# A change to a kernel

A Trainium2 kernel in Tile for eight cores. Each change is traced through the code before it is run; then its result is given, and at the end why.

## The inputs

From the reference program:

~~~python
D_MODEL = 1024
BATCH = 1
SEQ = 1024
DEPTH = 1
N_HEADS = 8
N_KV_HEADS = 2
HEAD_DIM = 64
GQA_GROUP = N_HEADS // N_KV_HEADS
ATTN_DIM = N_HEADS * HEAD_DIM
KV_DIM = N_KV_HEADS * HEAD_DIM
WINDOW = 128
ATTN_BLOCK = 128
ROT_DIM = HEAD_DIM // 4
ROPE_THETA = 500000.0
CONV_DIM = D_MODEL // 2
CONV_WIDTH = 3
SPLIT_SIZES = (ATTN_DIM, KV_DIM, KV_DIM, CONV_DIM, CONV_DIM, CONV_DIM, D_MODEL, D_MODEL)
PROJ_WIDTH = sum(SPLIT_SIZES)
SPLIT_POINTS = tuple(int(v) for v in np.cumsum(SPLIT_SIZES)[:-1])
N_GROUPS = 4
EXPERTS_PER_GROUP = 8
N_EXPERTS = N_GROUPS * EXPERTS_PER_GROUP
TOP_K = 2
D_FF_EXPERT = D_MODEL // 4
MOE_BLOCK = 128
NORM_EPS = 1e-6
MASK_VALUE = -1e30
kernel_name = "hybrid_swa_shortconv_hiermoe_encoder"
_drawn_inputs = setup_float32
def setup_float32(seed: int = 0) -> dict:
    key = jax.random.key(0)
    ks = jax.random.split(key, 20)
    f32 = jnp.float32
    def nrm(k, shape, fan_in):
        return jax.random.normal(k, shape, f32) * (fan_in ** -0.5)
    def gain(k, shape):
        return 1.0 + 0.02 * jax.random.normal(k, shape, f32)
    return {
        "x": jax.random.normal(ks[0], (BATCH, SEQ, D_MODEL), f32),
        "norm1_g": gain(ks[1], (DEPTH, D_MODEL)),
        "w_in": nrm(ks[2], (DEPTH, D_MODEL, PROJ_WIDTH), D_MODEL),
        "q_norm_g": gain(ks[3], (DEPTH, HEAD_DIM)),
        "k_norm_g": gain(ks[4], (DEPTH, HEAD_DIM)),
        "attn_sink": 0.5 * jax.random.normal(ks[5], (DEPTH, N_HEADS), f32),
        "conv_w": nrm(ks[6], (DEPTH, CONV_WIDTH, CONV_DIM), CONV_WIDTH),
        "conv_b": 0.02 * jax.random.normal(ks[7], (DEPTH, CONV_DIM), f32),
        "w_attn_proj": nrm(ks[8], (DEPTH, ATTN_DIM, D_MODEL), ATTN_DIM),
        "w_conv_proj": nrm(ks[9], (DEPTH, CONV_DIM, D_MODEL), CONV_DIM),
        "w_out": nrm(ks[10], (DEPTH, D_MODEL, D_MODEL), D_MODEL),
        "norm2_g": gain(ks[11], (DEPTH, D_MODEL)),
        "w_router_group": nrm(ks[12], (DEPTH, D_MODEL, N_GROUPS), D_MODEL),
        "b_router_group": 0.01 * jax.random.normal(ks[13], (DEPTH, N_GROUPS), f32),
        "w_router_expert": nrm(ks[14], (DEPTH, D_MODEL, N_EXPERTS), D_MODEL),
        "b_router_expert": 0.01 * jax.random.normal(ks[15], (DEPTH, N_EXPERTS), f32),
        "w_gate_e": nrm(ks[16], (DEPTH, N_EXPERTS, D_MODEL, D_FF_EXPERT), D_MODEL),
        "w_up_e": nrm(ks[17], (DEPTH, N_EXPERTS, D_MODEL, D_FF_EXPERT), D_MODEL),
        "w_down_e": nrm(ks[18], (DEPTH, N_EXPERTS, D_FF_EXPERT, D_MODEL), D_FF_EXPERT),
    }
def setup_float32(seed=0):
    import zlib
    import numpy as np
    out = dict(_drawn_inputs(seed))
    spreads = {}
    factors = {'q_norm_g': 7.428,
     'k_norm_g': 8.0,
     'attn_sink': 8.0,
     'conv_b': 3.126,
     'b_router_group': 7.681,
     'b_router_expert': 5.079}
    for name, (base, spread) in spreads.items():
        noise = np.random.default_rng([zlib.crc32(name.encode()), seed]).standard_normal(out[name].shape)
        drawn = base * np.exp(spread * noise) if base else spread * noise
        out[name] = __import__('jax').numpy.asarray(drawn.astype(out[name].dtype))
    for name, factor in factors.items():
        out[name] = (out[name] * factor).astype(out[name].dtype)
    return out
def setup_inputs():
    return {k: jnp.asarray(v).astype(jnp.bfloat16) for k, v in setup_float32(0).items()}
~~~

## The kernel

This version passes the check below. Parts that the changes do not touch are left out, as marked.

~~~python
import numpy as np
import ml_dtypes
import concourse.bass as bass
from concourse import mybir
from concourse.libnrt import ArmIdentity
from concourse.kernels.custom_comms.operand import get_peer_info
BF = mybir.dt.bfloat16
F32 = mybir.dt.float32
U32 = mybir.dt.uint32
I32 = mybir.dt.int32
ACT = mybir.ActivationFunctionType
OP = mybir.AluOpType
AX = mybir.AxisListType
G8 = [list(range(8))]
CAP = 20
CMAIN = 16
CEX = CAP - CMAIN
NEG = -1.0e30
PIECES = ((0, 256), (256, 512), (512, 768), (768, 1024))
def input_shard_spec():
    return {}
def _tables():
    bf = ml_dtypes.bfloat16
    half = 8
    inv = (500000.0 ** (-np.arange(0, 16, 2, dtype=np.float32) / np.float32(16))).astype(np.float32)
    rope = np.zeros((8, 128, 2, 16), np.float32)
    mask = np.zeros((8, 128, 256), np.float32)
    i = np.arange(128)[:, None]
    j = np.arange(128)[None, :]
    edge = np.ones((8, 128, 2), np.float32)
    for c in range(8):
        pos = (c * 128 + np.arange(128)).astype(np.float32)
        ang = pos[:, None] * inv[None, :]
        co, si = np.cos(ang), np.sin(ang)
        rope[c, :, 0, :half] = co
        rope[c, :, 0, half:] = co
        rope[c, :, 1, :half] = -si
        rope[c, :, 1, half:] = si
        mask[c, :, 0:128] = np.where(j >= i, 0.0, NEG)
        mask[c, :, 128:256] = np.where(j <= i, 0.0, NEG)
        if c == 0:
            mask[c, :, 0:128] = NEG
            edge[c, :, 0] = 0.0
        if c == 7:
            mask[c, :, 128:256] = NEG
            edge[c, :, 1] = 0.0
    ident = np.broadcast_to(np.eye(128, dtype=np.float32), (8, 128, 128))
    upper = np.broadcast_to((i < j).astype(np.float32), (8, 128, 128))
    iota = np.broadcast_to(np.arange(32, dtype=np.float32), (8, 128, 32))
    slot = np.broadcast_to(np.arange(CAP, dtype=np.float32) - 128.0, (8, 128, CAP))
    cb = np.concatenate([mask, ident, upper, iota, slot, edge], axis=2).astype(bf)
    return rope.reshape(8, 128, 32), cb
def kernel(tc, ins, outs):
    nc = tc.nc
    x = ins["x"]
    w_in = ins["w_in"]
    out = outs[0]
    rope_np, cb_np = _tables()
    rope_d = nc.inline_tensor(rope_np, name="rope_tab")
    cb_d = nc.inline_tensor(cb_np, name="const_tab")
    CBW = cb_np.shape[2]
    pid = nc.sync.partition_id()
    with (
        tc.sbuf_pool(name="const", bufs=1) as cp,
        tc.sbuf_pool(name="wexp", bufs=1) as wp,
    ):
        cbt = cp.tile([128, CBW], BF, name="cbt")
        ropet = cp.tile([128, 2, 16], F32, name="ropet")
        x_own = cp.tile([128, 1024], BF, name="x_own")
        mask = cbt[:, 0:256]
        ident = cbt[:, 256:384]
        upper = cbt[:, 384:512]
        iota32 = cbt[:, 512:544]
        slots = cbt[:, 544:544 + CAP]
        edge = cbt[:, 544 + CAP:546 + CAP]
        rows = cp.tile([32, 128], BF, name="rows")
        vec = cp.tile([1, 136], BF, name="vec")
        vec2 = cp.tile([1, 40], BF, name="vec2")
        zz = cp.tile([128, 512], BF, name="zz")
        ones = cp.tile([1, 128], BF, name="ones")
        prm = cp.tile([128, 32], F32, name="prm")
        bc = cp.tile([128, 176], F32, name="bc")
        wr = cp.tile([128, 8, 40], BF, name="wr")
        wrg = cp.tile([128, 8, 40], BF, name="wrg")
        mhalf = cp.tile([128, 16], F32, name="mhalf")
        x1 = cp.tile([128, 1024], F32, name="x1")
        h2s = cp.tile([128, 1024], BF, name="h2s")
        ms2 = cp.tile([128, 2], F32, name="ms2")
        rs2 = cp.tile([128, 1], F32, name="rs2")
        L = cp.tile([128, 40], F32, name="L")
        onec = cp.tile([128, 1], BF, name="onec")
        wge, wue, wde = [], [], []
        chain = []
        def wload(out_, in_):
            d = nc.sync.dma_start(out=out_, in_=in_)
            if len(chain) >= 3:
                tc.add_manual_dep(d.ins, chain[-3].ins.name, mybir.DependencyInfo(mybir.DependencyClass.Sync, mybir.DependencyReason.DATA), reason="few loads in flight")
            chain.append(d)
        def load_expert(t, nm_, e):
            ge = nc.sync.snap(pid * 4 + e)
            wload(t[:], ins[nm_][0, bass.ds(ge, 1), :, :].rearrange("o (k p) n -> p (o k) n", p=128))
        for e in range(3):
            wge.append(wp.tile([128, 8, 256], BF, name=f"wge{e}"))
            wue.append(wp.tile([128, 8, 256], BF, name=f"wue{e}"))
        wap = wp.tile([128, 4, 1024], BF, name="wap")
        wcp = wp.tile([128, 4, 1024], BF, name="wcp")
        wout = wp.tile([128, 8, 1024], BF, name="wout")
        FA = [wp.tile([128, 8, hi - lo], BF, name=f"FA{lo}") for lo, hi in PIECES]
        PA = {ArmIdentity(k, n=128).logical: ArmIdentity(k, n=128).pa for k in range(128)}
        def incs(src, dst):
            return bin(get_peer_info(src, dst).peer_dma_mask).count("1")
        nc.gpsimd.memset(zz[:], 0.0)
# ... lines 113 to 117 left out
        act0 = cp.tile([128, 1], F32, name="act0")
        nc.scalar.activation(out=act0[:], in_=mhalf[:, 0:1], func=ACT.Tanh)
        with tc.sbuf_pool(name="pa", bufs=1) as ap, tc.psum_pool(name="ps", bufs=8) as pp:
            def bank(name, dtype=F32, n=512):
                return pp.tile([128, n], dtype, name=name, tag="bank")
            wq = ap.tile([128, 8, 512], BF, name="wq")
            wkv = ap.tile([128, 8, 256], BF, name="wkv")
            wcc = ap.tile([128, 8, 512], BF, name="wcc")
            wcx = ap.tile([128, 8, 512], BF, name="wcx")
            wcb = ap.tile([128, 8, 512], BF, name="wcb")
            wg4 = [ap.tile([128, 8, 512], BF, name=f"wg{n}") for n in range(4)]
            KV = [ap.tile([128, 640], BF, name=f"KV{b}") for b in range(3)]
            UE = [ap.tile([128, 4], F32, name=f"UE{b}") for b in range(2)]
            UR = [ap.tile([128, 4], F32, name=f"UR{b}") for b in range(2)]
# ... lines 132 to 140 left out
            def wload_cols(t, c0, n):
                src = w_in[0, :, c0:c0 + n].rearrange("(k p) n -> p k n", p=128)
                for kk in range(2):
                    wload(t[:, kk * 4:kk * 4 + 4, :], src[:, kk * 4:kk * 4 + 4, :])
            kvsrc = w_in[0, :, 512:768].rearrange("(k p) n -> p k n", p=128)
            nc.sync.dma_start(out=wkv[:, 0:4, :], in_=kvsrc[:, 0:4, :])
            nc.sync.dma_start(out=x_own[:], in_=x[0, bass.ds(pid * 128, 128), :])
            nc.sync.dma_start(out=cbt[:], in_=cb_d[bass.ds(pid, 1), :, :].rearrange("o p f -> (o p) f"))
            nc.sync.dma_start(out=ropet[:].rearrange("p a d -> p (a d)"), in_=rope_d[bass.ds(pid, 1), :, :].rearrange("o p f -> (o p) f"))
            nc.sync.dma_start(out=wkv[:, 4:8, :], in_=kvsrc[:, 4:8, :])
            wload_cols(wq, 0, 512)
            wload_cols(wcc, 1280, 512)
            wload_cols(wcx, 1792, 512)
            wload_cols(wcb, 768, 512)
            wload_cols(wg4[0], 2304, 512)
            wload_cols(wg4[1], 3328, 512)
# ... lines 157 to 174 left out
            def dummy(n):
                for _ in range(n):
                    nc.tensor.matmul(wm_ps[:], lhsT=zz[:, 0:128], rhs=zz[:], start=True, stop=True)
            dummy(9)
            hT = ap.tile([128, 8, 128], BF, name="hT")
            hL = ap.tile([128, 8, 128], BF, name="hL")
            junk = ap.tile([128, 1024], BF, name="junk")
            ms = ap.tile([128, 2], F32, name="ms")
            rs = ap.tile([128, 1], F32, name="rs")
            dg = ap.tile([128, 128], BF, name="dg")
            nc.scalar.activation(out=junk[:, 0:512], in_=x_own[:, 0:512], func=ACT.Square, scale=1.0 / 32, accum_out=ms[:, 0:1])
            nc.vector.scalar_tensor_tensor(out=junk[:, 512:1024], in0=x_own[:, 512:1024], scalar=1.0 / 1024, in1=x_own[:, 512:1024], op0=OP.mult, op1=OP.mult, accum_out=ms[:, 1:2])
            nc.vector.scalar_tensor_tensor(out=ms[:, 0:1], in0=ms[:, 0:1], scalar=1e-6, in1=ms[:, 1:2], op0=OP.add, op1=OP.add)
            nc.gpsimd.tensor_tensor(out=rs[:], in0=ms[:, 0:1], in1=mhalf[:, 0:1], op=OP.pow)
            nc.gpsimd.memset(FA[0][:], 0.0)
            pr_ps = bank("pr_ps", BF, 1024)
            nc.tensor.transpose(pr_ps[:, 0:32], rows[:], ident[0:32, 0:32])
            dummy(3)
            nc.vector.tensor_copy(out=prm[:], in_=pr_ps[:, 0:32])
# ... lines 194 to 202 left out
            nc.tensor.matmul(bc_ps[:, 0:136], lhsT=ones[:], rhs=vec[:], start=True, stop=True)
            nc.vector.tensor_tensor(out=hT[:, 0:4, :], in0=hps[0][:].rearrange("p (k t) -> p k t", k=4), in1=g1[:, 0:4].unsqueeze(2).to_broadcast([128, 4, 128]), op=OP.mult)
            for k in range(4, 8):
                nc.scalar.activation(out=hT[:, k, :], in_=hps[1][:, (k - 4) * 128:(k - 3) * 128], func=ACT.Copy, scale=g1[:, k:k + 1])
            for k in range(8):
                nc.vector.scalar_tensor_tensor(out=hL[:, k, :], in0=hps[k // 4][:, (k % 4) * 128:(k % 4 + 1) * 128], scalar=g1[:, k:k + 1], in1=hT[:, k, :], op0=OP.mult, op1=OP.subtract)
            nc.vector.tensor_copy(out=bc[:, 0:136], in_=bc_ps[:, 0:136])
            gq = bc[:, 0:64]
            gk = bc[:, 64:128]
            kgt = cp.tile([128, 64], F32, name="kgt")
            qtab = cp.tile([128, 2, 16], F32, name="qtab")
            nsink = cp.tile([128, 8], F32, name="nsink")
            nc.vector.tensor_scalar(kgt[:, 0:16], gk[:, 0:16], 8.0, None, OP.mult)
            nc.vector.scalar_tensor_tensor(out=kgt[:, 16:64], in0=gk[:, 16:64], scalar=8.0, in1=gq[:, 16:64], op0=OP.mult, op1=OP.mult)
            nc.vector.tensor_tensor(out=qtab[:, 0, :], in0=ropet[:, 0], in1=gq[:, 0:16], op=OP.mult)
            nc.vector.tensor_tensor(out=qtab[:, 1, 0:8], in0=ropet[:, 1, 0:8], in1=gq[:, 8:16], op=OP.mult)
            nc.vector.tensor_tensor(out=qtab[:, 1, 8:16], in0=ropet[:, 1, 8:16], in1=gq[:, 0:8], op=OP.mult)
            nc.vector.tensor_scalar(nsink[:], sink, -1.0, None, OP.mult)
            qhl = ap.tile([128, 8, 2, 64], BF, name="qhl")
            khl = ap.tile([128, 2, 2, 2, 64], BF, name="khl")
            kv_ps = bank("kv_ps")
            for k in range(8):
                nc.tensor.matmul(kv_ps[:, 0:256], lhsT=hT[:, k, :], rhs=wkv[:, k, :], start=(k == 0), stop=False)
            q_ps = bank("q_ps")
            for k in range(8):
                nc.tensor.matmul(q_ps[:], lhsT=hT[:, k, :], rhs=wq[:, k, :], start=(k == 0), stop=(k == 7))
                if k == 3:
                    for j in range(8):
                        nc.tensor.matmul(kv_ps[:, 0:128], lhsT=hL[:, j, :], rhs=wkv[:, j, 0:128], start=False, stop=(j == 7))
            def rope(dst, src, tab, n, nm):
                t1 = ap.tile([128, n, 16], F32, name="t1" + nm)
                t2 = ap.tile([128, n, 16], F32, name="t2" + nm)
                nc.vector.tensor_tensor(out=t2[:, :, 0:8], in0=src[:, :, 8:16], in1=tab[:, 1, 0:8].unsqueeze(1).to_broadcast([128, n, 8]), op=OP.mult)
                nc.vector.tensor_tensor(out=t2[:, :, 8:16], in0=src[:, :, 0:8], in1=tab[:, 1, 8:16].unsqueeze(1).to_broadcast([128, n, 8]), op=OP.mult)
                nc.vector.tensor_tensor(out=t1[:], in0=src[:, :, 0:16], in1=tab[:, 0].unsqueeze(1).to_broadcast([128, n, 16]), op=OP.mult)
                nc.vector.tensor_tensor(out=dst, in0=t1[:], in1=t2[:], op=OP.add)
            exch = tc.collective(replica_groups=G8, shared_outs=[KV[0][:], KV[2][:], UR[0][:], UR[1][:]], sems=2, alternate_barrier_sems=True)
            cx_ = exch.__enter__()
            def arms():
                for arm in tc.SwitchCoreId([mybir.EngineType.Pool], n=128):
                    r = arm.logical % 8
                    base = arm.logical - r
                    yield arm.pa, PA[base + (r + 1) % 8], PA[base + (r + 7) % 8]
            def send(me, dst, out_, in_, sem):
                pi = get_peer_info(me, dst)
                cx_.remote_dma(out_, in_, remote_sem=sem, pid=pi.peer_pid, routing_id=pi.peer_routing_id, dma_engine_mask=pi.peer_dma_mask)
            k3 = kv_ps[:, 0:128].rearrange("p (h d) -> p h d", h=2)
            sqk = ap.tile([128, 2, 64], F32, name="sqk")
            ssk = ap.tile([128, 2], F32, name="ssk")
            rk = ap.tile([128, 2], F32, name="rk")
            kn = ap.tile([128, 2, 64], F32, name="kn")
            nc.scalar.activation(out=sqk[:], in_=k3, func=ACT.Square)
            nc.scalar.copy(out=KV[1][:, 512:640], in_=kv_ps[:, 128:256])
            nc.vector.tensor_tensor(out=kn[:], in0=k3, in1=kgt[:].unsqueeze(1).to_broadcast([128, 2, 64]), op=OP.mult)
            nc.vector.tensor_reduce(out=ssk[:], in_=sqk[:], axis=AX.X, op=OP.add)
            nc.vector.tensor_scalar(ssk[:], ssk[:], 64e-6, None, OP.add)
            nc.gpsimd.tensor_tensor(out=rk[:], in0=ssk[:], in1=mhalf[:, 0:2], op=OP.pow)
            rope(kn[:, :, 0:16], kn, ropet, 2, "k")
            nc.vector.tensor_tensor(out=sqk[:], in0=kn[:], in1=rk[:].unsqueeze(2).to_broadcast([128, 2, 64]), op=OP.mult)
            nc.scalar.copy(out=khl[:, 0], in_=sqk[:].unsqueeze(2).to_broadcast([128, 2, 2, 64]))
            nc.vector.tensor_tensor(out=khl[:, 1], in0=sqk[:].unsqueeze(2).to_broadcast([128, 2, 2, 64]), in1=khl[:, 0], op=OP.subtract)
            cc_ps = bank("cc_ps")
            def chan(ps, w, j):
                for k in range(8):
                    nc.tensor.matmul(ps[:, j * 128:(j + 1) * 128], lhsT=w[:, k, j * 128:(j + 1) * 128], rhs=hT[:, k, :], start=(k == 0), stop=(k == 7))
            chan(cc_ps, wcc, 0)
            chan(cc_ps, wcc, 1)
            kt_ps = bank("kt_ps", BF, 1024)
            for z in range(2):
                for h in range(2):
                    nc.tensor.transpose(kt_ps[:, (2 * z + h) * 128:(2 * z + h + 1) * 128], khl[:, z, h, :, :], ident)
            nc.vector.tensor_copy(out=KV[1][:, 0:512], in_=kt_ps[:, 0:512])
            for me, nxt, prv in arms():
                send(me, nxt, KV[0][:], KV[1][:], cx_.sems[0])
                send(me, prv, KV[2][:], KV[1][:], cx_.sems[0])
            for j in range(2, 4):
                chan(cc_ps, wcc, j)
            q3 = q_ps[:].rearrange("p (h d) -> p h d", h=8)
            qr = ap.tile([128, 8, 16], F32, name="qr")
            sqq = ap.tile([128, 8, 64], F32, name="sqq")
            ssq = ap.tile([128, 8], F32, name="ssq")
            nrq = ap.tile([128, 8], F32, name="nrq")
            rq = ap.tile([128, 8], F32, name="rq")
            nc.scalar.copy(out=qhl[:, :, 0, 16:64], in_=q3[:, :, 16:64])
            rope(qr[:], q3, qtab, 8, "q")
            nc.scalar.copy(out=qhl[:, :, 0, 0:16], in_=qr[:])
            nc.vector.tensor_tensor(out=qhl[:, :, 1, 16:64], in0=q3[:, :, 16:64], in1=qhl[:, :, 0, 16:64], op=OP.subtract)
            nc.vector.tensor_tensor(out=qhl[:, :, 1, 0:16], in0=qr[:], in1=qhl[:, :, 0, 0:16], op=OP.subtract)
            nc.scalar.activation(out=sqq[:], in_=q3, func=ACT.Square)
            nc.vector.tensor_reduce(out=ssq[:], in_=sqq[:], axis=AX.X, op=OP.add)
            nc.vector.tensor_scalar(ssq[:], ssq[:], 64e-6, None, OP.add)
            nc.gpsimd.tensor_tensor(out=rq[:], in0=ssq[:], in1=mhalf[:, 0:8], op=OP.pow)
            for me, nxt, prv in arms():
                cx_.wait_inc(cx_.sems[0], incs(nxt, me) + incs(prv, me), acquire=[KV[0][:], KV[2][:]])
            qT = ap.tile([128, 8, 128], BF, name="qT")
            qt_ps = bank("qt_ps", BF, 1024)
            for h in range(8):
                nc.tensor.transpose(qt_ps[:, h * 128:(h + 1) * 128], qhl[:, h, :, :], ident)
            nc.scalar.copy(out=qT[:, 0:4].rearrange("p h t -> p (h t)"), in_=qt_ps[:, 0:512])
            nc.vector.tensor_copy(out=qT[:, 4:8].rearrange("p h t -> p (h t)"), in_=qt_ps[:, 512:1024])
            nc.vector.tensor_scalar(nrq[:], rq[:], -1.0, None, OP.mult)
            cT = ap.tile([128, 4, 128], BF, name="cT")
            u = ap.tile([128, 4, 130], F32, name="u", tag="m00")
            cv = ap.tile([128, 4, 128], F32, name="cv", tag="m11")
            cxs = ap.tile([128, 512], F32, name="cxs", tag="m01")
            cx_ps = bank("cx_ps")
            for j in range(4):
                chan(cx_ps, wcx, j)
            nc.scalar.copy(out=cxs[:], in_=cx_ps[:])
            nc.vector.tensor_tensor(out=u[:, :, 1:129], in0=cc_ps[:].rearrange("p (j t) -> p j t", j=4), in1=cxs[:].rearrange("p (j t) -> p j t", j=4), op=OP.mult)
            nc.vector.tensor_copy(out=UE[0][:], in_=u[:, :, 1])
            nc.vector.tensor_copy(out=UE[1][:], in_=u[:, :, 128])
            for me, nxt, prv in arms():
                send(me, nxt, UR[0][:], UE[1][:], cx_.sems[1])
                send(me, prv, UR[1][:], UE[0][:], cx_.sems[1])
                cx_.wait_inc(cx_.sems[1], incs(nxt, me) + incs(prv, me), acquire=[UR[0][:], UR[1][:]])
            exch.__exit__(None, None, None)
            for n in range(1, len(PIECES)):
                nc.gpsimd.memset(FA[n][:], 0.0)
            mx = ap.tile([128, 8], F32, name="mx")
            nm = ap.tile([128, 8], F32, name="nm")
            sm = ap.tile([128, 8], F32, name="sm")
            pr = ap.tile([128, 8, 384], BF, name="pr")
            pT = ap.tile([128, 8, 384], BF, name="pT")
            gps = {}
            ths = {}
            def gate_cols(i, d):
                if d == 0:
                    gps[i] = bank(f"g_ps{i}")
                for k in range(8):
                    nc.tensor.matmul(gps[i][:, d * 128:(d + 1) * 128], lhsT=wg4[i][:, k, d * 128:(d + 1) * 128], rhs=hT[:, k, :], start=(k == 0), stop=(k == 7))
            def tanh(i):
                ths[i] = ap.tile([128, 512], F32, name=f"th{i}")
                nc.scalar.activation(out=ths[i][:], in_=gps[i][:], func=ACT.Tanh, scale=0.5)
            def scores(h):
                s_ps = bank(f"s_ps{h}")
                for b in (1, 0, 2):
                    sb = slice(b * 128, (b + 1) * 128)
                    for z in range(2):
                        c0 = (2 * z + h // 4) * 128
                        nc.tensor.matmul(s_ps[:, sb], lhsT=qT[:, h, :], rhs=KV[b][:, c0:c0 + 128], start=(z == 0), stop=(z == 1 and b == 1))
                    if b != 1:
                        nc.tensor.matmul(s_ps[:, sb], lhsT=ident, rhs=mask[:, (b // 2) * 128:(b // 2 + 1) * 128], start=False, stop=True)
                nc.vector.tensor_reduce(out=mx[:, h:h + 1], in_=s_ps[:, 0:384], axis=AX.X, op=OP.max)
                nc.vector.scalar_tensor_tensor(out=nm[:, h:h + 1], in0=mx[:, h:h + 1], scalar=nrq[:, h:h + 1], in1=nsink[:, h:h + 1], op0=OP.mult, op1=OP.min)
                nc.scalar.activation(out=pr[:, h, :], in_=s_ps[:, 0:384], func=ACT.Exp, scale=rq[:, h:h + 1], bias=nm[:, h:h + 1], accum_out=sm[:, h:h + 1])
            def ptrans(h):
                pt_ps = bank(f"pt_ps{h}", BF, 1024)
                for b in range(3):
                    nc.tensor.transpose(pt_ps[:, b * 128:(b + 1) * 128], pr[:, h, b * 128:(b + 1) * 128], ident)
                if h % 2 == 0:
                    nc.vector.tensor_copy(out=pT[:, h, :], in_=pt_ps[:, 0:384])
                else:
                    nc.scalar.copy(out=pT[:, h, :], in_=pt_ps[:, 0:384])
            cb_ps = bank("cb_ps")
            fill = [(chan, cb_ps, wcb, j) for j in range(4)] + [(gate_cols, 0, d) for d in range(4)] + [(gate_cols, 1, d) for d in range(4)]
            def filler():
                if fill:
                    f, *ar = fill.pop(0)
                    f(*ar)
                    if f is gate_cols and ar[1] == 3:
                        tanh(ar[0])
            def taps(j):
                if j == 0:
                    nc.vector.tensor_scalar(u[:, :, 0], UR[0][:], edge[:, 0:1], None, OP.mult)
                    nc.vector.tensor_scalar(u[:, :, 129], UR[1][:], edge[:, 1:2], None, OP.mult)
                nc.scalar.activation(out=cv[:, j, :], in_=u[:, j, 0:128], func=ACT.Identity, scale=prm[:, 16 + j:17 + j], bias=prm[:, 28 + j:29 + j])
                nc.vector.scalar_tensor_tensor(out=cv[:, j, :], in0=u[:, j, 1:129], scalar=prm[:, 20 + j:21 + j], in1=cv[:, j, :], op0=OP.mult, op1=OP.add)
                nc.vector.scalar_tensor_tensor(out=cv[:, j, :], in0=u[:, j, 2:130], scalar=prm[:, 24 + j:25 + j], in1=cv[:, j, :], op0=OP.mult, op1=OP.add)
            filler()
            filler()
            for h in range(8):
                scores(h)
                if h >= 2:
                    filler()
                if h >= 3:
                    ptrans(h - 3)
            for h in range(5, 8):
                ptrans(h)
            sk = ap.tile([128, 8], F32, name="sk")
            rden = ap.tile([128, 8], F32, name="rden")
# ... lines 384 to 391 left out
            at = ap.tile([128, 8, 64], BF, name="at")
# ... lines 393 to 395 left out
            aT = ap.tile([128, 4, 128], BF, name="aT")
# ... lines 397 to 405 left out
            mT = ap.tile([128, 8, 128], BF, name="mT")
            def proj(hf, n, w, src):
                p_ps = bank(f"p_ps{hf}{n}")
                for d in range(4):
                    dd = hf * 512 + d * 128
                    for k in range(4):
                        nc.tensor.matmul(p_ps[:, d * 128:(d + 1) * 128], lhsT=w[:, k, dd:dd + 128], rhs=src[:, k, :], start=(k == 0), stop=(k == 3))
                return p_ps
            def gated(hf, n, p_ps):
                mm = ap.tile([128, 512], F32, name=f"mm{n}", tag=f"m{n}{hf}")
                nc.vector.scalar_tensor_tensor(out=mm[:], in0=ths[2 * hf + n][:], scalar=1.0, in1=p_ps[:], op0=OP.add, op1=OP.mult)
                return mm
            def merge(hf, m0, m1):
                nc.vector.tensor_tensor(out=mT[:, hf * 4:hf * 4 + 4, :].rearrange("p k t -> p (k t)"), in0=m0[:], in1=m1[:], op=OP.add)
            ma0 = gated(0, 0, proj(0, 0, wap, aT))
# ... lines 421 to 433 left out
            x1b = ap.tile([128, 1024], BF, name="x1b", tag="sqq")
            x1T = ap.tile([128, 8, 128], BF, name="x1T", tag="qhl")
# ... lines 436 to 468 left out
        with tc.sbuf_pool(name="pm", bufs=1, reuse_waits="tile") as mp:
# ... lines 470 to 473 left out
            def pair(name, dtype=F32, n=512):
                return p2.tile([128, 2, n], dtype, name=name, tag="pair")
            wge.append(mp.tile([128, 8, 256], BF, name="wge3"))
            wue.append(mp.tile([128, 8, 256], BF, name="wue3"))
            wde = [mp.tile([128, 2, 1024], BF, name=f"wde{e}") for e in range(4)]
            SD = [mp.tile([128, 8, 2, 4 * CAP], BF, name=f"SD{n}") for n in range(4)]
            XR = [mp.tile([128, 8, 2, 4, CAP], BF, name=f"XR{n}") for n in range(4)]
            YX = [mp.tile([128, 512], BF, name=f"YX{n}") for n in range(2)]
            XY = [mp.tile([128, 512], BF, name=f"XY{n}") for n in range(2)]
            YS = [mp.tile([128, 4, 512], BF, name=f"YS{n}") for n in range(2)]
            YR = [mp.tile([128, 4, 512], BF, name=f"YR{n}") for n in range(2)]
            fin = [mp.tile([128, hi - lo], BF, name=f"fin{lo}") for lo, hi in PIECES]
            gt = mp.tile([128, 8], F32, name="gt")
            gi = mp.tile([128, 8], U32, name="gi")
            gf = mp.tile([128, 1], F32, name="gf")
            pen = mp.tile([128, 4], F32, name="pen")
            Lm = mp.tile([128, 32], F32, name="Lm")
            et = mp.tile([128, 8], F32, name="et")
            ei = mp.tile([128, 8], U32, name="ei")
            ef = mp.tile([128, 2], F32, name="ef")
            oh1 = mp.tile([128, 32], BF, name="oh1")
            M = mp.tile([128, 32], BF, name="M")
            posm = mp.tile([128, 32], BF, name="posm")
            P = mp.tile([128, 32, CAP], BF, name="P")
            ng = mp.tile([128, 2], F32, name="ng")
            eg = mp.tile([128, 4], F32, name="eg")
            sg = mp.tile([128, 1], F32, name="sg")
            e2 = mp.tile([128, 1], F32, name="e2")
            wts = mp.tile([128, 2], F32, name="wts")
            W1 = mp.tile([128, 32], F32, name="W1")
            W = mp.tile([128, 32], F32, name="W")
            ovm = mp.tile([128, 32], BF, name="ovm")
            ovW = mp.tile([128, 32], F32, name="ovW")
            ovc = mp.tile([128, 1], F32, name="ovc")
            ovb = mp.tile([128, 1], BF, name="ovb")
            cnt = mp.tile([1, 1], I32, name="cnt")
            PWm = mp.tile([128, 4, 8, CMAIN], BF, name="PWm")
            PWx = mp.tile([128, 4, 8, CEX], BF, name="PWx")
            CT = mp.tile([128, 5, 128], BF, name="CT")
            with tc.collective(replica_groups=G8, shared_outs=[t[:] for t in XR + XY + YR + FA], sems=10, alternate_barrier_sems=True) as cc:
                order = tc.manual_schedule(engines={mybir.EngineType.PE, mybir.EngineType.Activation, mybir.EngineType.DVE, mybir.EngineType.Pool})
                order.__enter__()
                warm_ps = p1.tile([128, 512], F32, name="warm_ps")
                def warm(gate, n):
                    nc.tensor.matmul(warm_ps[:, 0:32], lhsT=ident, rhs=gate, start=True, stop=True)
                    for _ in range(n):
                        nc.tensor.matmul(warm_ps[:], lhsT=zz[:, 0:128], rhs=zz[:], start=True, stop=True)
# ... lines 521 to 531 left out
                pos_ps = p1.tile([128, 512], F32, name="pos_ps")
# ... lines 533 to 539 left out
                def gate_weights():
                    nc.vector.tensor_scalar(ng[:, 0:1], gt[:, 0:1], -1.0, None, OP.mult)
                    nc.vector.tensor_scalar(ng[:, 1:2], et[:, 0:1], -1.0, None, OP.mult)
                    nc.scalar.activation(out=eg[:], in_=L[:, 0:4], func=ACT.Exp, bias=ng[:, 0:1], accum_out=sg[:])
                    nc.scalar.activation(out=e2[:], in_=et[:, 1:2], func=ACT.Exp, bias=ng[:, 1:2])
                    nc.vector.scalar_tensor_tensor(out=sg[:], in0=e2[:], scalar=1.0, in1=sg[:], op0=OP.add, op1=OP.mult)
                    nc.vector.reciprocal(out=wts[:, 0:1], in_=sg[:])
                    nc.vector.tensor_tensor(out=wts[:, 1:2], in0=wts[:, 0:1], in1=e2[:], op=OP.mult)
                    nc.vector.tensor_scalar(W1[:], iota32, ef[:, 1:2], wts[:, 1:2], OP.is_equal, OP.mult)
                    nc.vector.scalar_tensor_tensor(out=W[:], in0=oh1[:], scalar=wts[:, 0:1], in1=W1[:], op0=OP.mult, op1=OP.add)
# ... lines 550 to 572 left out
                with tc.If(n_over > 0):
                    gate_weights()
                    nc.vector.tensor_tensor(out=ovW[:], in0=ovm[:], in1=W[:], op=OP.mult)
                    h2T = mp.tile([128, 8, 128], BF, name="h2T")
                    ht_ps = p2.tile([128, 2, 1024], BF, name="ht_ps", tag="pair")
# ... lines 578 to 581 left out
                    fw = [mp.tile([128, 8, 256], BF, name=f"fw{i}") for i in range(2)]
                    fd = mp.tile([128, 2, 1024], BF, name="fd")
                    fth = mp.tile([128, 256], F32, name="fth")
                    fhid = mp.tile([128, 2, 128], BF, name="fhid")
                    fov = mp.tile([128, 1], F32, name="fov")
# ... lines 587 to 604 left out
                order.__enter__()
                cc.wait_inc(cc.sems[0], winc[0], acquire=[XR[0][:]])
                for t, nm_, e in [(wge[3], "w_gate_e", 3), (wue[3], "w_up_e", 3)] + [(wde[e], "w_down_e", e) for e in range(4)]:
                    nc.vector.tensor_copy(out=t[:, 0, 0:1], in_=XR[0][:, 0, 0, 0, 0:1])
# ... lines 609 to 612 left out
                for n in range(1, 4):
                    cc.wait_inc(cc.sems[n], winc[n], acquire=[XR[n][:]])
                for PWt, lo, n in ((PWm, 0, CMAIN), (PWx, CMAIN, CEX)):
                    nc.gpsimd.tensor_tensor(out=PWt[:].rearrange("p e c s -> p c e s"), in0=P[:, :, lo:lo + n].rearrange("p (c e) s -> p c e s", c=8),
# ... lines 617 to 621 left out
                def one(name, dtype=F32, n=512):
                    return p3.tile([128, n], dtype, name=name, tag="one")
                hids, hidx = [], []
                for e in range(4):
# ... lines 626 to 630 left out
                    th = mp.tile([128, 16 * CAP], F32, name="the", bufs=2)
                    nc.scalar.activation(out=th[:], in_=gu[0][:, 0:16 * CAP], func=ACT.Tanh, scale=0.5)
                    vv = mp.tile([128, 16 * CAP], F32, name="vve", bufs=2)
                    nc.vector.scalar_tensor_tensor(out=vv[:], in0=th[:], scalar=1.0, in1=gu[1][:, 0:16 * CAP], op0=OP.add, op1=OP.mult)
                    hm = mp.tile([128, 2, 8 * CMAIN], BF, name=f"hid{e}")
                    hx = mp.tile([128, 2, 8 * CEX], BF, name=f"hidx{e}")
# ... lines 637 to 649 left out
                def down(n, e):
                    y_ps = one(f"y_ps{n}{e}")
                    for f in range(2):
                        nc.tensor.matmul(y_ps[:], lhsT=hids[e][:, f, :], rhs=wde[e][:, f, n * 512:(n + 1) * 512], start=(f == 0), stop=(f == 1))
                    if e % 2 == 0:
                        nc.vector.tensor_copy(out=YS[n][:, e, :], in_=y_ps[:])
                    else:
                        nc.scalar.copy(out=YS[n][:, e, :], in_=y_ps[:])
                def down_extra(n):
                    y_ps = one(f"y_ps{n}x")
                    for e in range(4):
                        for f in range(2):
                            nc.tensor.matmul(y_ps[32 * e:32 * e + 32, :], lhsT=hidx[e][:, f, :], rhs=wde[e][:, f, n * 512:(n + 1) * 512], start=(f == 0), stop=(f == 1), tile_position=(0, 32 * e))
                    nc.vector.tensor_copy(out=YX[n][:, 0:256], in_=y_ps[:, 0:256])
                    nc.scalar.copy(out=YX[n][:, 256:512], in_=y_ps[:, 256:512])
                def send_pair(n, q):
                    ytot[n] += cc.remote_dma_broadcast_einops(YR[n][:, 2 * q:2 * q + 2, :].rearrange("p e d -> p (e d)"), YS[n][:, 2 * q:2 * q + 2, :].rearrange("p e d -> p (e d)"),
                                                              remote_sem=cc.sems[4 + n], rearrange="R (S a) d -> S (R a) d", sizes={"a": CMAIN})
                def send_extra(n):
                    ytot[n] += cc.remote_dma_broadcast_einops(XY[n][:], YX[n][:], remote_sem=cc.sems[4 + n], rearrange="R (e S s) d -> S (e R s) d", sizes={"e": 4, "s": CEX})
                    cc.wait_inc(cc.sems[4 + n], ytot[n], acquire=[YR[n][:], XY[n][:]])
                def combine(g):
                    lo, hi = PIECES[g]
                    n, c0 = lo // 512, lo % 512
                    w = hi - lo
                    f_ps = one(f"f_ps{g}")
                    for t in range(4):
                        nc.tensor.matmul(f_ps[:, 0:w], lhsT=CT[:, t, :], rhs=YR[n][:, t, c0:c0 + w], start=(t == 0), stop=False)
                    nc.tensor.matmul(f_ps[:, 0:w], lhsT=CT[:, 4, :], rhs=XY[n][:, c0:c0 + w], start=False, stop=True)
                    nc.vector.tensor_tensor(out=fin[g][:], in0=f_ps[:, 0:w], in1=x1[:, lo:hi], op=OP.add)
                def gather(gs, waits):
                    for arm in tc.SwitchCoreId([mybir.EngineType.Pool], n=128):
                        r = arm.logical % 8
                        root = arm.logical - r
                        pi = get_peer_info(arm.pa, PA[root])
                        for g in gs:
                            cc.remote_dma(FA[g][:, r, :], fin[g][:], remote_sem=cc.sems[6 + g], pid=pi.peer_pid, routing_id=pi.peer_routing_id, dma_engine_mask=pi.peer_dma_mask)
                        if r == 0:
                            total = sum(incs(PA[root + q], arm.pa) for q in range(8))
                            for w in waits:
                                cc.wait_inc(cc.sems[6 + w], total, acquire=[FA[w][:]])
                for e in range(4):
                    down(0, e)
                    if e % 2 == 1:
                        send_pair(0, e // 2)
                down_extra(0)
                send_extra(0)
                down(1, 0)
                down(1, 1)
                send_pair(1, 0)
                down(1, 2)
                down(1, 3)
                combine(0)
                combine(1)
                gather([0, 1], [])
                down_extra(1)
                send_pair(1, 1)
                send_extra(1)
                combine(2)
                combine(3)
                gather([2, 3], [0, 1, 2, 3])
                order.__exit__(None, None, None)
            p3c.__exit__(None, None, None)
            for g, (lo, hi) in enumerate(PIECES):
                nc.sync.dma_start(out=out[0, :, lo:hi].rearrange("(r p) f -> p r f", p=128), in_=FA[g][:])
~~~

## The check

Each version is built for the chip and then run in the instruction-level simulator with its race detector on. The run must end, and the outputs must be finite and agree with the reference within bounds. A version can fail by a data race, a semaphore race, a deadlock, NaN or inf, wrong values, a read of memory that it has not written, or a refusal by the build. The simulator fills memory that was never written with NaN and refuses most reads of bytes that still belong to an earlier tile. Tile gives a tile its slot at its first write; tiles of one tag take their slots in the order in which the code first writes them, while other ready work may be reordered; a deadlock over slots is found when the kernel is built. The race detector takes semaphore waits and drains, with what follows from them, as order. Queue order serves between TensorE's matmuls and transposes, except in the row-tile case below; on another engine it does not order a compute instruction's write after an earlier compute instruction's read, whatever the distance. It also counts as data races, when nothing orders them, two engines on one PSUM bank and 32-partition quadrant, reads included; two matmuls from different row tiles of one tiling mode into one bank and quadrant; and two Pool instructions in which different Q7 cores both read or both write the same 16 partitions, the cores being counted from each operand's start partition. A wait on an engine's compute instruction covers its earlier compute instructions. Most reads of SBUF or PSUM bytes last written under another tensor's name are refused, padding included.

## Change 1, to the kernel above

~~~diff
--- before.py
+++ after.py
@@ -49,14 +49,13 @@
     iota = np.broadcast_to(np.arange(32, dtype=np.float32), (8, 128, 32))
     slot = np.broadcast_to(np.arange(CAP, dtype=np.float32) - 128.0, (8, 128, CAP))
     cb = np.concatenate([mask, ident, upper, iota, slot, edge], axis=2).astype(bf)
-    return rope.reshape(8, 128, 32), cb
+    return np.concatenate([rope.reshape(8, 128, 32), np.ascontiguousarray(cb).view(np.float32)], axis=2)
 def kernel(tc, ins, outs):
     nc = tc.nc
     x = ins["x"]
     w_in = ins["w_in"]
     out = outs[0]
-    rope_np, cb_np = _tables()
-    rope_d = nc.inline_tensor(rope_np, name="rope_tab")
+    cb_np = _tables()
     cb_d = nc.inline_tensor(cb_np, name="const_tab")
     CBW = cb_np.shape[2]
     pid = nc.sync.partition_id()
@@ -64,15 +63,16 @@
         tc.sbuf_pool(name="const", bufs=1) as cp,
         tc.sbuf_pool(name="wexp", bufs=1) as wp,
     ):
-        cbt = cp.tile([128, CBW], BF, name="cbt")
-        ropet = cp.tile([128, 2, 16], F32, name="ropet")
+        cbt = cp.tile([128, CBW], F32, name="cbt")
         x_own = cp.tile([128, 1024], BF, name="x_own")
-        mask = cbt[:, 0:256]
-        ident = cbt[:, 256:384]
-        upper = cbt[:, 384:512]
-        iota32 = cbt[:, 512:544]
-        slots = cbt[:, 544:544 + CAP]
-        edge = cbt[:, 544 + CAP:546 + CAP]
+        ropet = cbt[:, 0:32].rearrange("p (a d) -> p a d", a=2)
+        cbb = cbt[:].bitcast(BF)
+        mask = cbb[:, 64:320]
+        ident = cbb[:, 320:448]
+        upper = cbb[:, 448:576]
+        iota32 = cbb[:, 576:608]
+        slots = cbb[:, 608:608 + CAP]
+        edge = cbb[:, 608 + CAP:610 + CAP]
         rows = cp.tile([32, 128], BF, name="rows")
         vec = cp.tile([1, 136], BF, name="vec")
         vec2 = cp.tile([1, 40], BF, name="vec2")
@@ -142,12 +142,9 @@
                 src = w_in[0, :, c0:c0 + n].rearrange("(k p) n -> p k n", p=128)
                 for kk in range(2):
                     wload(t[:, kk * 4:kk * 4 + 4, :], src[:, kk * 4:kk * 4 + 4, :])
-            kvsrc = w_in[0, :, 512:768].rearrange("(k p) n -> p k n", p=128)
-            nc.sync.dma_start(out=wkv[:, 0:4, :], in_=kvsrc[:, 0:4, :])
+            nc.sync.dma_start(out=wkv[:], in_=w_in[0, :, 512:768].rearrange("(k p) n -> p k n", p=128))
             nc.sync.dma_start(out=x_own[:], in_=x[0, bass.ds(pid * 128, 128), :])
             nc.sync.dma_start(out=cbt[:], in_=cb_d[bass.ds(pid, 1), :, :].rearrange("o p f -> (o p) f"))
-            nc.sync.dma_start(out=ropet[:].rearrange("p a d -> p (a d)"), in_=rope_d[bass.ds(pid, 1), :, :].rearrange("o p f -> (o p) f"))
-            nc.sync.dma_start(out=wkv[:, 4:8, :], in_=kvsrc[:, 4:8, :])
             wload_cols(wq, 0, 512)
             wload_cols(wcc, 1280, 512)
             wload_cols(wcx, 1792, 512)
@@ -186,7 +183,6 @@
             nc.vector.scalar_tensor_tensor(out=junk[:, 512:1024], in0=x_own[:, 512:1024], scalar=1.0 / 1024, in1=x_own[:, 512:1024], op0=OP.mult, op1=OP.mult, accum_out=ms[:, 1:2])
             nc.vector.scalar_tensor_tensor(out=ms[:, 0:1], in0=ms[:, 0:1], scalar=1e-6, in1=ms[:, 1:2], op0=OP.add, op1=OP.add)
             nc.gpsimd.tensor_tensor(out=rs[:], in0=ms[:, 0:1], in1=mhalf[:, 0:1], op=OP.pow)
-            nc.gpsimd.memset(FA[0][:], 0.0)
             pr_ps = bank("pr_ps", BF, 1024)
             nc.tensor.transpose(pr_ps[:, 0:32], rows[:], ident[0:32, 0:32])
             dummy(3)
@@ -206,18 +202,18 @@
                 nc.scalar.activation(out=hT[:, k, :], in_=hps[1][:, (k - 4) * 128:(k - 3) * 128], func=ACT.Copy, scale=g1[:, k:k + 1])
             for k in range(8):
                 nc.vector.scalar_tensor_tensor(out=hL[:, k, :], in0=hps[k // 4][:, (k % 4) * 128:(k % 4 + 1) * 128], scalar=g1[:, k:k + 1], in1=hT[:, k, :], op0=OP.mult, op1=OP.subtract)
-            nc.vector.tensor_copy(out=bc[:, 0:136], in_=bc_ps[:, 0:136])
+            nc.scalar.copy(out=bc[:, 0:136], in_=bc_ps[:, 0:136])
             gq = bc[:, 0:64]
             gk = bc[:, 64:128]
             kgt = cp.tile([128, 64], F32, name="kgt")
             qtab = cp.tile([128, 2, 16], F32, name="qtab")
             nsink = cp.tile([128, 8], F32, name="nsink")
-            nc.vector.tensor_scalar(kgt[:, 0:16], gk[:, 0:16], 8.0, None, OP.mult)
-            nc.vector.scalar_tensor_tensor(out=kgt[:, 16:64], in0=gk[:, 16:64], scalar=8.0, in1=gq[:, 16:64], op0=OP.mult, op1=OP.mult)
-            nc.vector.tensor_tensor(out=qtab[:, 0, :], in0=ropet[:, 0], in1=gq[:, 0:16], op=OP.mult)
-            nc.vector.tensor_tensor(out=qtab[:, 1, 0:8], in0=ropet[:, 1, 0:8], in1=gq[:, 8:16], op=OP.mult)
-            nc.vector.tensor_tensor(out=qtab[:, 1, 8:16], in0=ropet[:, 1, 8:16], in1=gq[:, 0:8], op=OP.mult)
-            nc.vector.tensor_scalar(nsink[:], sink, -1.0, None, OP.mult)
+            nc.gpsimd.tensor_tensor(out=kgt[:, 16:64], in0=gk[:, 16:64], in1=gq[:, 16:64], op=OP.mult)
+            nc.gpsimd.tensor_copy(out=kgt[:, 0:16], in_=gk[:, 0:16])
+            nc.gpsimd.tensor_tensor(out=qtab[:, 0, :], in0=ropet[:, 0], in1=gq[:, 0:16], op=OP.mult)
+            nc.gpsimd.tensor_tensor(out=qtab[:, 1, 0:8], in0=ropet[:, 1, 0:8], in1=gq[:, 8:16], op=OP.mult)
+            nc.gpsimd.tensor_tensor(out=qtab[:, 1, 8:16], in0=ropet[:, 1, 8:16], in1=gq[:, 0:8], op=OP.mult)
+            nc.gpsimd.tensor_scalar(nsink[:], sink, -1.0, None, OP.mult)
             qhl = ap.tile([128, 8, 2, 64], BF, name="qhl")
             khl = ap.tile([128, 2, 2, 2, 64], BF, name="khl")
             kv_ps = bank("kv_ps")
@@ -229,6 +225,12 @@
                 if k == 3:
                     for j in range(8):
                         nc.tensor.matmul(kv_ps[:, 0:128], lhsT=hL[:, j, :], rhs=wkv[:, j, 0:128], start=False, stop=(j == 7))
+            def chan(ps, w, hf):
+                for j in range(4):
+                    for k in range(4 * hf, 4 * hf + 4):
+                        nc.tensor.matmul(ps[:, j * 128:(j + 1) * 128], lhsT=w[:, k, j * 128:(j + 1) * 128], rhs=hT[:, k, :], start=(k == 0 and j == 0), stop=(k == 7 and j == 3))
+            cc_ps = bank("cc_ps")
+            chan(cc_ps, wcc, 0)
             def rope(dst, src, tab, n, nm):
                 t1 = ap.tile([128, n, 16], F32, name="t1" + nm)
                 t2 = ap.tile([128, n, 16], F32, name="t2" + nm)
@@ -251,49 +253,41 @@
             ssk = ap.tile([128, 2], F32, name="ssk")
             rk = ap.tile([128, 2], F32, name="rk")
             kn = ap.tile([128, 2, 64], F32, name="kn")
-            nc.scalar.activation(out=sqk[:], in_=k3, func=ACT.Square)
-            nc.scalar.copy(out=KV[1][:, 512:640], in_=kv_ps[:, 128:256])
-            nc.vector.tensor_tensor(out=kn[:], in0=k3, in1=kgt[:].unsqueeze(1).to_broadcast([128, 2, 64]), op=OP.mult)
-            nc.vector.tensor_reduce(out=ssk[:], in_=sqk[:], axis=AX.X, op=OP.add)
-            nc.vector.tensor_scalar(ssk[:], ssk[:], 64e-6, None, OP.add)
-            nc.gpsimd.tensor_tensor(out=rk[:], in0=ssk[:], in1=mhalf[:, 0:2], op=OP.pow)
-            rope(kn[:, :, 0:16], kn, ropet, 2, "k")
-            nc.vector.tensor_tensor(out=sqk[:], in0=kn[:], in1=rk[:].unsqueeze(2).to_broadcast([128, 2, 64]), op=OP.mult)
-            nc.scalar.copy(out=khl[:, 0], in_=sqk[:].unsqueeze(2).to_broadcast([128, 2, 2, 64]))
-            nc.vector.tensor_tensor(out=khl[:, 1], in0=sqk[:].unsqueeze(2).to_broadcast([128, 2, 2, 64]), in1=khl[:, 0], op=OP.subtract)
-            cc_ps = bank("cc_ps")
-            def chan(ps, w, j):
-                for k in range(8):
-                    nc.tensor.matmul(ps[:, j * 128:(j + 1) * 128], lhsT=w[:, k, j * 128:(j + 1) * 128], rhs=hT[:, k, :], start=(k == 0), stop=(k == 7))
-            chan(cc_ps, wcc, 0)
-            chan(cc_ps, wcc, 1)
-            kt_ps = bank("kt_ps", BF, 1024)
-            for z in range(2):
-                for h in range(2):
-                    nc.tensor.transpose(kt_ps[:, (2 * z + h) * 128:(2 * z + h + 1) * 128], khl[:, z, h, :, :], ident)
-            nc.vector.tensor_copy(out=KV[1][:, 0:512], in_=kt_ps[:, 0:512])
-            for me, nxt, prv in arms():
-                send(me, nxt, KV[0][:], KV[1][:], cx_.sems[0])
-                send(me, prv, KV[2][:], KV[1][:], cx_.sems[0])
-            for j in range(2, 4):
-                chan(cc_ps, wcc, j)
             q3 = q_ps[:].rearrange("p (h d) -> p h d", h=8)
             qr = ap.tile([128, 8, 16], F32, name="qr")
             sqq = ap.tile([128, 8, 64], F32, name="sqq")
             ssq = ap.tile([128, 8], F32, name="ssq")
             nrq = ap.tile([128, 8], F32, name="nrq")
             rq = ap.tile([128, 8], F32, name="rq")
+            nc.scalar.activation(out=sqk[:], in_=k3, func=ACT.Square, scale=0.125)
+            nc.vector.tensor_tensor(out=kn[:], in0=k3, in1=kgt[:].unsqueeze(1).to_broadcast([128, 2, 64]), op=OP.mult)
+            nc.scalar.copy(out=KV[1][:, 512:640], in_=kv_ps[:, 128:256])
+            nc.vector.tensor_reduce(out=ssk[:], in_=sqk[:], axis=AX.X, op=OP.add)
+            nc.vector.tensor_scalar(ssk[:], ssk[:], 1e-6, None, OP.add)
+            nc.gpsimd.tensor_tensor(out=rk[:], in0=ssk[:], in1=mhalf[:, 0:2], op=OP.pow)
+            rope(kn[:, :, 0:16], kn, ropet, 2, "k")
+            nc.scalar.activation(out=sqq[:], in_=q3, func=ACT.Square)
             nc.scalar.copy(out=qhl[:, :, 0, 16:64], in_=q3[:, :, 16:64])
+            nc.vector.tensor_tensor(out=khl[:, 0], in0=kn[:].unsqueeze(2).to_broadcast([128, 2, 2, 64]), in1=rk[:].unsqueeze(2).unsqueeze(3).to_broadcast([128, 2, 2, 64]), op=OP.mult)
+            for h in range(2):
+                nc.vector.scalar_tensor_tensor(out=khl[:, 1, h], in0=kn[:, h].unsqueeze(1).to_broadcast([128, 2, 64]), scalar=rk[:, h:h + 1], in1=khl[:, 0, h], op0=OP.mult, op1=OP.subtract)
+            kt_ps = bank("kt_ps", BF, 1024)
+            for z in range(2):
+                for h in range(2):
+                    nc.tensor.transpose(kt_ps[:, (2 * z + h) * 128:(2 * z + h + 1) * 128], khl[:, z, h, :, :], ident)
+            chan(cc_ps, wcc, 1)
             rope(qr[:], q3, qtab, 8, "q")
+            nc.vector.tensor_copy(out=KV[1][:, 0:512], in_=kt_ps[:, 0:512])
             nc.scalar.copy(out=qhl[:, :, 0, 0:16], in_=qr[:])
             nc.vector.tensor_tensor(out=qhl[:, :, 1, 16:64], in0=q3[:, :, 16:64], in1=qhl[:, :, 0, 16:64], op=OP.subtract)
             nc.vector.tensor_tensor(out=qhl[:, :, 1, 0:16], in0=qr[:], in1=qhl[:, :, 0, 0:16], op=OP.subtract)
-            nc.scalar.activation(out=sqq[:], in_=q3, func=ACT.Square)
             nc.vector.tensor_reduce(out=ssq[:], in_=sqq[:], axis=AX.X, op=OP.add)
             nc.vector.tensor_scalar(ssq[:], ssq[:], 64e-6, None, OP.add)
+            for me, nxt, prv in arms():
+                send(me, nxt, KV[0][:], KV[1][:], cx_.sems[0])
+                send(me, prv, KV[2][:], KV[1][:], cx_.sems[0])
+                cx_.wait_inc(cx_.sems[0], incs(nxt, me) + incs(prv, me), acquire=[KV[0][:], KV[2][:]])
             nc.gpsimd.tensor_tensor(out=rq[:], in0=ssq[:], in1=mhalf[:, 0:8], op=OP.pow)
-            for me, nxt, prv in arms():
-                cx_.wait_inc(cx_.sems[0], incs(nxt, me) + incs(prv, me), acquire=[KV[0][:], KV[2][:]])
             qT = ap.tile([128, 8, 128], BF, name="qT")
             qt_ps = bank("qt_ps", BF, 1024)
             for h in range(8):
@@ -306,8 +300,8 @@
             cv = ap.tile([128, 4, 128], F32, name="cv", tag="m11")
             cxs = ap.tile([128, 512], F32, name="cxs", tag="m01")
             cx_ps = bank("cx_ps")
-            for j in range(4):
-                chan(cx_ps, wcx, j)
+            chan(cx_ps, wcx, 0)
+            chan(cx_ps, wcx, 1)
             nc.scalar.copy(out=cxs[:], in_=cx_ps[:])
             nc.vector.tensor_tensor(out=u[:, :, 1:129], in0=cc_ps[:].rearrange("p (j t) -> p j t", j=4), in1=cxs[:].rearrange("p (j t) -> p j t", j=4), op=OP.mult)
             nc.vector.tensor_copy(out=UE[0][:], in_=u[:, :, 1])
@@ -317,7 +311,7 @@
                 send(me, prv, UR[1][:], UE[0][:], cx_.sems[1])
                 cx_.wait_inc(cx_.sems[1], incs(nxt, me) + incs(prv, me), acquire=[UR[0][:], UR[1][:]])
             exch.__exit__(None, None, None)
-            for n in range(1, len(PIECES)):
+            for n in range(len(PIECES)):
                 nc.gpsimd.memset(FA[n][:], 0.0)
             mx = ap.tile([128, 8], F32, name="mx")
             nm = ap.tile([128, 8], F32, name="nm")
@@ -355,7 +349,7 @@
                 else:
                     nc.scalar.copy(out=pT[:, h, :], in_=pt_ps[:, 0:384])
             cb_ps = bank("cb_ps")
-            fill = [(chan, cb_ps, wcb, j) for j in range(4)] + [(gate_cols, 0, d) for d in range(4)] + [(gate_cols, 1, d) for d in range(4)]
+            fill = [(chan, cb_ps, wcb, hf) for hf in range(2)] + [(gate_cols, 0, d) for d in range(4)] + [(gate_cols, 1, d) for d in range(4)]
             def filler():
                 if fill:
                     f, *ar = fill.pop(0)
@@ -369,11 +363,9 @@
                 nc.scalar.activation(out=cv[:, j, :], in_=u[:, j, 0:128], func=ACT.Identity, scale=prm[:, 16 + j:17 + j], bias=prm[:, 28 + j:29 + j])
                 nc.vector.scalar_tensor_tensor(out=cv[:, j, :], in0=u[:, j, 1:129], scalar=prm[:, 20 + j:21 + j], in1=cv[:, j, :], op0=OP.mult, op1=OP.add)
                 nc.vector.scalar_tensor_tensor(out=cv[:, j, :], in0=u[:, j, 2:130], scalar=prm[:, 24 + j:25 + j], in1=cv[:, j, :], op0=OP.mult, op1=OP.add)
-            filler()
-            filler()
             for h in range(8):
                 scores(h)
-                if h >= 2:
+                if h >= 1:
                     filler()
                 if h >= 3:
                     ptrans(h - 3)
@@ -688,6 +680,7 @@
                             total = sum(incs(PA[root + q], arm.pa) for q in range(8))
                             for w in waits:
                                 cc.wait_inc(cc.sems[6 + w], total, acquire=[FA[w][:]])
+                wt_ps = one("wt_ps")
                 for e in range(4):
                     down(0, e)
                     if e % 2 == 1:
@@ -699,15 +692,15 @@
                 send_pair(1, 0)
                 down(1, 2)
                 down(1, 3)
-                combine(0)
-                combine(1)
-                gather([0, 1], [])
+                send_pair(1, 1)
                 down_extra(1)
-                send_pair(1, 1)
                 send_extra(1)
-                combine(2)
-                combine(3)
-                gather([2, 3], [0, 1, 2, 3])
+                for g in range(4):
+                    if g == 2:
+                        for _ in range(8):
+                            nc.tensor.matmul(wt_ps[:], lhsT=zz[:, 0:128], rhs=zz[:], start=True, stop=True)
+                    combine(g)
+                gather([0, 1, 2, 3], [0, 1, 2, 3])
                 order.__exit__(None, None, None)
             p3c.__exit__(None, None, None)
             for g, (lo, hi) in enumerate(PIECES):
~~~

### Trace

1. The diff in order.
- `_tables` returns one f32 table: rope, then the bf16 constants viewed as f32. `cbt` becomes F32; `ropet`, `mask` to `edge` become views of it.
- `wkv` is loaded by one DMA, and the rope DMA goes.
- The `FA[0]` memset moves behind the halo exchange.
- The `bc` copy moves to ScalarE; `kgt`, `qtab`, `nsink` move to Pool, and the factor 8 goes.
- `chan` takes a half of k, with one `start` per bank; `cc_ps` opens earlier.
- The k chain is rewritten (`khl` straight from `kn` and `rk`), and the q work is interleaved.
- The KV sends and their wait share one switch.
- The `fill` list shrinks to 10, and the two leading `filler()` calls go.
- The tail gets `wt_ps`, a new send order and a single `gather`.

2. Table layout. The bf16 part is 256+128+128+32+20+2 = 566 wide, or 1132 bytes, which makes 283 f32. With 32 rope words, CBW = 315, so `cbb` has 630 bf16. Rope fills bf16 0 to 63. Mask is 64:320, ident 320:448, upper 448:576, iota 576:608, slots 608:628 and edge 628:630, which ends exactly at 630. Could a pair of bf16 form a NaN as f32? The high half holds a finite bf16, so the exponent is never all ones. Where the high half is 0 the word may be a subnormal, but concatenation and DMA keep the dtype and move bytes. One DMA writes all of `cbt` under one name before any view reads it, and bf16 offsets are 2-byte aligned. `ropet[:, 0]` and `tab[:, 1, 0:8]` still index a [128, 2, 16] view. This closes.

3. `wkv`: both halves had `(k p) n -> p k n`; one DMA writes the same [128, 8, 256]. The removed rope DMA's bytes now arrive with `cbt`.

4. `FA[0]`: the loop `range(len(PIECES))` runs n = 0 to 3 before the second collective, whose `shared_outs` contain FA. The first remote write into FA comes only in `gather`. Every FA is still cleared once and first.

5. Constants on Pool. `bc_ps` is in PSUM and is read by ScalarE, which is allowed; Pool reads only `bc`, `ropet` and the sink slice, all SBUF. `kgt[:, 16:64]` and `kgt[:, 0:16]` cover all 64 columns. `qtab` and `nsink` are completely written. All operands start at partition 0, so each Q7 core keeps its own 16 partitions. Readers on VectorE get semaphores from the scheduler.

6. Arithmetic of k. Before: 8·k·g·(sum + 64e-6)^-0.5. Now `scale=0.125` under Square gives sum/64, plus 1e-6, to the power -0.5; this equals 8·(sum + 64e-6)^-0.5. The factor 8 is exactly replaced, and q keeps its own 64e-6 form.

7. Shapes of `khl`. `khl[:, 0]` is [128, 2, 2, 64]; `kn.unsqueeze(2)` broadcasts the duplicate axis, and `rk` as [128, 2, 1, 1] broadcasts the last two. For h = 0 and h = 1, `khl[:, 1, h]` is [128, 2, 64], scalar `rk[:, h:h + 1]`, minus `khl[:, 0, h]`. The product is recomputed in fp32 before the subtraction, so the low part is the true rounding residue. All inputs start at partition 0.

8. `chan` accumulation. Does a lone `start` at k=0, j=0 corrupt columns j=1..3? The Trainium skill's PSUM page says a first matmul clears the bits of the whole 2 KiB bank over its quadrants, and a later matmul without the flag overwrites where the bit is clear. Half 0: j=0 k=0 clears and writes columns 0:128; k=1..3 add. j=1 k=0 finds clear bits, overwrites 128:256, then adds; j=3 likewise. Half 1: k=4..7 add to each column block, with `stop` at j=3, k=7. No second `start` falls in the bank. Between halves, `kt_ps` transposes or `s_ps` matmuls go to other banks, because `cc_ps` and `cb_ps` remain live. The old per-j starts also gave full sums; the new sums match. `stop` only on the last block has no observable effect on the hardware per that page.

9. Interleaving on `q_ps` and `kv_ps`. ScalarE squares and copies while VectorE reads the same bank. These are tracked accesses of one tensor, and Tile serializes two engines on a same bank within a tensor. `sqk` is now only the square and is reduced before anything reuses it.

10. Exchange. In each arm two sends go out, then a wait for `incs(nxt, me) + incs(prv, me)`. `KV[1]` has its two writers, the ScalarE copy of 512:640 and the VectorE copy of 0:512, both earlier in the code. Can the wait block what a peer needs? Each core sends before it waits, and `rk`, needed for `KV[1]`, is computed by Pool earlier. `rq`'s pow sits after the wait and feeds only scores, not `KV[1]`. No cycle.

11. Fill list. h=1..7 pops seven: cb half 0 and half 1, gate 0 d0 to d3 (tanh 0), gate 1 d0. Three remain against four earlier. The calls that drain them are in left-out lines 384 to 405; `if fill` tolerates surplus calls. Slots are taken at first write, so `cb_ps` is now taken after `s_ps0` and `s_ps1`. At h=7 `cb_ps` and `g_ps1` are held beside `s_ps` and `pt_ps` tiles that VectorE and ScalarE free without later PE work; eight buffers suffice for that.

12. Tail. `send_pair(1, 1)` reads `YS[1][:, 2:4]`, written by `down(1, 2)` and `down(1, 3)` just before. `send_extra(1)` waits for the full `ytot[1]`. `combine(0)` reads `YR[0]`, acquired earlier. `gather([0, 1, 2, 3], ...)` sends each `fin[g]` after its combine; core 0 waits on semaphores 6 to 9, inside `sems=10`, with the same totals. Nothing on PE waits for the removed early gather.

13. `wt_ps` is first written at g=2, eight matmuls with `start=True` from zeroed `zz`, no reader. Its slot's earlier user is read by VectorE or ScalarE ahead of it, with no dependence on later PE work, so the slot comes free. TensorE's own order covers the repeats.

14. Weighing: no fault was met. The riskiest new access is the single-start `chan`, closed by the whole-bank clearing of `start=(k == 0 and j == 0)` and by writing each block before adding to it. Residual doubt lies in the left-out filler lines and the pool sizes. The forecast is a pass.

Verdict before the run: it passes the check (chance of passing: 85 in 100).

### Result

The version passed the check.

## Why change 1 passed

A near version produced NaN or inf:

~~~text
concourse.bass_interp.WorkerFailure: Worker process crashed during simulation: 1 (exit code 1), 2 (exit code 1), 3 (exit code 1), 4 (exit code 1), 5 (exit code 1), 6 (exit code 1), 7 (exit code 1), 8 (exit code 1)
Worker 1 raised bass_rust.NonfiniteError: const_tab has 390 nan elements, 0.4836309523809524%
(The other workers' errors are in this exception's `raised`, and on stderr.)
~~~

From that version to this one:

~~~diff
--- before.py
+++ after.py
@@ -50,5 +50,5 @@
     slot = np.broadcast_to(np.arange(CAP, dtype=np.float32) - 128.0, (8, 128, CAP))
     cb = np.concatenate([mask, ident, upper, iota, slot, edge], axis=2).astype(bf)
-    return np.concatenate([rope.reshape(8, 128, 32).view(bf), cb], axis=2)
+    return np.concatenate([rope.reshape(8, 128, 32), np.ascontiguousarray(cb).view(np.float32)], axis=2)
 def kernel(tc, ins, outs):
     nc = tc.nc
@@ -64,13 +64,14 @@
         tc.sbuf_pool(name="wexp", bufs=1) as wp,
     ):
-        cbt = cp.tile([128, CBW], BF, name="cbt")
+        cbt = cp.tile([128, CBW], F32, name="cbt")
         x_own = cp.tile([128, 1024], BF, name="x_own")
-        ropet = cbt[:, 0:64].bitcast(F32).rearrange("p (a d) -> p a d", a=2)
-        mask = cbt[:, 64:320]
-        ident = cbt[:, 320:448]
-        upper = cbt[:, 448:576]
-        iota32 = cbt[:, 576:608]
-        slots = cbt[:, 608:608 + CAP]
-        edge = cbt[:, 608 + CAP:610 + CAP]
+        ropet = cbt[:, 0:32].rearrange("p (a d) -> p a d", a=2)
+        cbb = cbt[:].bitcast(BF)
+        mask = cbb[:, 64:320]
+        ident = cbb[:, 320:448]
+        upper = cbb[:, 448:576]
+        iota32 = cbb[:, 576:608]
+        slots = cbb[:, 608:608 + CAP]
+        edge = cbb[:, 608 + CAP:610 + CAP]
         rows = cp.tile([32, 128], BF, name="rows")
         vec = cp.tile([1, 136], BF, name="vec")
@@ -228,5 +229,5 @@
                 for j in range(4):
                     for k in range(4 * hf, 4 * hf + 4):
-                        nc.tensor.matmul(ps[:, j * 128:(j + 1) * 128], lhsT=w[:, k, j * 128:(j + 1) * 128], rhs=hT[:, k, :], start=(k == 0 and j == 0), stop=(k == 7))
+                        nc.tensor.matmul(ps[:, j * 128:(j + 1) * 128], lhsT=w[:, k, j * 128:(j + 1) * 128], rhs=hT[:, k, :], start=(k == 0 and j == 0), stop=(k == 7 and j == 3))
             cc_ps = bank("cc_ps")
             chan(cc_ps, wcc, 0)
~~~

The fragile place is the merged constant table. It holds float32 rope values and bf16 constants in one tensor, so at least one group is stored under a dtype that is not its own.

The near version stored everything as bf16, with `rope.reshape(8, 128, 32).view(bf)`. Each rope value became two bf16 halves. The lower half is raw mantissa bits, and some of those read as bf16 NaN. Its run stopped with "const_tab has 390 nan elements, 0.4836309523809524%". That is 390 of 80640, one core's 128 × 630 bf16 elements.

This version does the reverse: `np.ascontiguousarray(cb).view(np.float32)`. The upper half of each word is then a finite bf16 constant, -1e30 included, so the word's exponent is never all ones. The rope words are ordinary sines and cosines.

`cbt` is F32, and only `cbb = cbt[:].bitcast(BF)` reads it as bf16. The offsets agree: 32 rope words are 64 bf16, and 64 + 566 = 630, where `edge` ends. The rule, that the simulator refuses NaN in most operands that an instruction or a DMA reads, in the dtype of the view through which it is read, comes from the simulator's source.

The one-`start` `chan` stays right because the first matmul clears the whole bank's bits and later blocks overwrite, as the Trainium skill's PSUM page states.

On a chip. No chip run of this version is shown, and a pass in the simulator leaves that open.

The trace in hindsight. The forecast was right. Step 2 decided it, by asking whether a pair of bf16 could form a NaN as f32; the near version's message, from the opposite packing, confirms that NaN in the merged table was a real risk. Step 8 closes the shared-bank accumulation correctly.

Step 10 is false in "then a wait for `incs(nxt, me) + incs(prv, me)`" as something that the call itself executes: `wait_inc` by default only declares the count, and later accesses to `KV[0]` and `KV[2]` wait. Step 12 repeats this with "`send_extra(1)` waits for the full `ytot[1]`" and "core 0 waits on semaphores 6 to 9"; those calls only declare too, and later accesses to the buffers in `acquire=` wait. Both conclusions stand.

Step 5 rested on the left-out definition of `sink`, step 11 on the left-out filler calls, and step 13 on the left-out pool sizes. The pass settles these doubts for the simulator.

To carry over. When float32 and bf16 constants are merged into one tensor, check whether any word reads as NaN in the dtype of a view through which an instruction or a DMA reads it: halves of a float32 can be bf16 NaN, while a pair of bf16 whose upper one is finite cannot be a float32 NaN.
